# A change to a kernel

A Trainium2 kernel in raw Bass. Each change is traced through the code before it is run; then its result is given, and at the end why.

## The inputs

From the reference program:

~~~python
D_MODEL = 1024
BATCH = 1
SEQ = 512
DEPTH = 2
HEAD_DIM = 64
MIX_WIDTH = D_MODEL
HG_WIDTH = MIX_WIDTH // 4
S5_WIDTH = MIX_WIDTH // 4
ATTN_WIDTH = MIX_WIDTH - HG_WIDTH - S5_WIDTH
HG_HEADS = HG_WIDTH // HEAD_DIM
HG_CHUNK = 16
ATTN_HEADS = ATTN_WIDTH // HEAD_DIM
KV_HEADS = 2
KV_WIDTH = KV_HEADS * HEAD_DIM
Q_BLOCK = 128
ROPE_THETA = 10000.0
GRID_W = 64
S5_CH_PER_GROUP = 16
S5_GROUPS = S5_WIDTH // S5_CH_PER_GROUP
S5_STATE = 64
N_EXPERT_GROUPS = 4
EXPERTS_PER_GROUP = 8
N_EXPERTS = N_EXPERT_GROUPS * EXPERTS_PER_GROUP
TOP_K_IN_GROUP = 2
EXPERT_FF = D_MODEL // 2
MOE_BLOCK = 128
NORM_EPS = 1e-6
IN_SPLITS = (HG_WIDTH, HG_WIDTH, HG_WIDTH, HG_WIDTH, HG_WIDTH, ATTN_WIDTH, KV_WIDTH, KV_WIDTH, S5_WIDTH)
IN_WIDTH = sum(IN_SPLITS)
IN_OFFSETS = tuple(sum(IN_SPLITS[:i + 1]) for i in range(len(IN_SPLITS) - 1))
kernel_name = "hybrid_hgrn2_gqa_s5_hmoe_encoder"
~~~

The reference program's inputs, by name, type and shape:

~~~text
x: float32 [1, 512, 1024]
norm1_g: float32 [2, 1024]
w_in: float32 [2, 1024, 2304]
hgrn_lower_bounds: float32 [2, 2, 256]
hgrn_norm_g: float32 [2, 64]
attn_q_norm_g: float32 [2, 64]
attn_k_norm_g: float32 [2, 64]
s5_a_re: float32 [2, 2, 16, 64]
s5_a_im: float32 [2, 2, 16, 64]
s5_log_dt: float32 [2, 2, 16]
s5_b_re: float32 [2, 2, 16, 64, 16]
s5_b_im: float32 [2, 2, 16, 64, 16]
s5_c_re: float32 [2, 2, 16, 16, 64]
s5_c_im: float32 [2, 2, 16, 16, 64]
s5_d: float32 [2, 256]
s5_w_glu: float32 [2, 256, 256]
s5_b_glu: float32 [2, 256]
w_out: float32 [2, 1024, 1024]
norm2_g: float32 [2, 1024]
router_group_w: float32 [2, 1024, 4]
router_group_b: float32 [2, 4]
router_expert_w: float32 [2, 1024, 32]
router_expert_b: float32 [2, 32]
expert_w_gate: float32 [2, 32, 1024, 512]
expert_w_up: float32 [2, 32, 1024, 512]
expert_w_down: float32 [2, 32, 512, 1024]
final_norm_g: float32 [1024]
~~~

## The kernel

This version passes the check below. Parts that the changes do not touch are left out, as marked.

~~~python
from contextlib import ExitStack
import numpy as np
import concourse.bass as bass
from concourse import mybir
F32 = mybir.dt.float32
I32 = mybir.dt.int32
ALU = mybir.AluOpType
ACT = mybir.ActivationFunctionType
AX = mybir.AxisListType
P = 128
D = 1024
T = 512
L = 2
NB = T // P
KT = D // P
HD = 64
# ... lines 17 to 26 left out
NK = T // SC
NPOW = SC + 1
NE = 32
EG = 4
EPG = NE // EG
FF = 512
FT = FF // P
CAP = 64
GRP = 4
WIN = 96
GC = GRP // 2 * WIN
# ... lines 38 to 45 left out
RW = EG + NE
EPS = 1e-6
SCALE = HD ** -0.5
BIG = 1000.0
NEG = 1.0e30
TWO_PI = 2.0 * np.pi
ROUND = 12582912.0
FAR = 4096.0
def _cols(spec):
    at, out = 0, {}
# ... lines 56 to 65 left out
PACK, PACK_W = _cols([
# ... lines 67 to 71 left out
def trunk(nc, x_in, w_in, w_out, pack, s5p, gains, wg, wu, wd, consts, out):
    ctx = ExitStack()
    with ctx:
# ... lines 75 to 86 left out
        both_sb = sb("consts_and_pack_sb", [P, MIXER_AT + 7 * FF])
# ... lines 88 to 91 left out
        small = sb("small", [P, 64])
# ... lines 93 to 97 left out
        def cst(name):
            a, n = CONST[name]
            return C[:, a:a + n]
# ... lines 101 to 107 left out
        kept = hbuf[:, 0:4096].rearrange("p (b d) -> p b d", b=NB)
        hT = hbuf[:, 4096:8192].rearrange("p (k t) -> p k t", k=KT)
        def tile(buf, at, n=T):
            return buf[:, at:at + n]
        Z = [tile(raw, 512 * i) for i in range(HG)]
# ... lines 113 to 175 left out
        rt = [route[:, 160 * i:160 * i + 160] for i in range(12)]
        rlT = raw[:, 1024:1536]
        pick = raw[:, 0:NB * GC].rearrange("p (b s) -> p b s", b=NB)
        slot_ids = raw[:, 768:768 + GC]
        squares = [raw[:, at:at + D] for at in (2048, 4096, 5120, 6144)]
        second = hbuf[:, 6144:6144 + NB * GC].rearrange("p (b s) -> p b s", b=NB)
# ... lines 182 to 198 left out
        banks = ctx.enter_context(nc.psum_tensor("bank", [P, 8, 512], F32))
        pb = [banks[:, i, :] for i in range(8)]
# ... lines 201 to 210 left out
        mean_sq, rms, rstd = small[:, 36:40], small[:, 44:48], small[:, 40:44]
        def load_w_in(sp, layer, i):
            width = 4096 if i < 4 else 2048
            sp.dma_start(ring[:, i, 0:width], w_in[layer, :, 4096 * i:4096 * i + width]).then_inc(s_win[i], 16)
        names = dict(
# ... lines 216 to 221 left out
            h_k="DVE: k of a head", h_l="ACT: log of the forget gates of a head", h_c="DVE: those summed along chunks",
            h_f="ACT: decay and its inverse of a head", head="DVE: decayed q, k of a head",
            r_sq="ACT: rope squares", r_y="DVE: rope gained tile", r_pe="PE: rope sums",
            r_ln="ACT: rope log mean squares", r_rs="ACT: rope rstd", r_done="DVE: rope tile done",
            ke_t="PE: k_end transposed", ke_e="ACT: k_end^T evacuated", hs_pe="PE: HGRN scores",
            hs_m="DVE: HGRN scores masked", kv="PE: chunk k v of a head",
            kv_e="ACT: chunk k v evacuated, after the decay rows", state="DVE: chunk states",
            ho="PE: HGRN outputs of a pair of heads", ho_s="ACT: HGRN output of a pair, its squares",
            ho_m="PE: HGRN square sums", ho_r="ACT: HGRN logarithms of both pairs, then rstd of each", o_a="DVE: o_a of a pair",
            qk="PE: attention scores", mx="DVE: row maxima",
            ex="ACT: probabilities", pn="DVE: inverse sums of a unit", pt="PE: probabilities transposed",
            pt_e="ACT: transposed probabilities evacuated", pv="PE: attention output of a unit, inverse sums by row",
            pn_e="DVE: inverse sums by row evacuated", o_b="DVE: o_b of a unit", u5="u stored, loaded by chunk, then S5 chunk matrix loaded",
            ang="Pool: S5 angles, denominators",
            bc="Pool: S5 Bt^T, forward Ct, backward Ct, decay rows", tab="Pool: S5 rotations for 32 chunks, then for all",
            kp="PE: S5 kernels of a direction", ke="S5 kernels evacuated", kdiag="DVE: S5 kernel diagonal",
            bt="PE: Bt of a bank", bt_e="ACT: odd banks of Bt evacuated",
            bt_v="DVE: even banks of Bt evacuated",
            xin="PE: S5 chunk inputs of a quarter", xr="DVE: sine, cosine parts of a quarter", xw="PE: sine parts with halves swapped",
            z="DVE: S5 quarters scanned",
            zs="PE: S5 states swapped", xs="DVE: S5 states", y5="PE: S5 outputs", y5_e="ACT: S5 outputs, first half",
# ... lines 243 to 252 stand in the diff
            gu="PE: gate and up", ee="ACT: tanh(gate/2)", ec="DVE: up to tanh(gate/2) read", hid="DVE: hidden rows", ht="PE: hidden transposed", ht_e="DVE: hidden^T evacuated",
            dn="PE: down", ye="ACT: expert rows evacuated", cb="PE: weighted selections turned, rows combined",
            cv="DVE: weighted selections built, those evacuated", moe="DVE: MoE residual, at last the final rows of a block")
        BY_LAYER = ("xp", "xp_e", "gu", "ee", "ec", "hid", "ht", "ht_e", "dn", "ye", "oh", "oc",
# ... lines 257 to 268 stand in the diff
        slot_even = [sem(f"slot{i}") for i in range(3)]
        slot_third = [sem(f"slot{i}") for i in range(6, 9)]
        tenth = [sem("tenth_slot"), sem("eleventh_slot")]
        slots = [slot_even + [sem(f"slot{i}_{j}") for i in range(3, 6)] + slot_third + tenth for j in range(L)]
        y_out = [sem(f"y_rows{i}_stored") for i in range(2)]
        STORED = 16 * LATE // 2
        def of_layer(layer):
            return sems[layer], lambda name: PER_LAYER[name] * layer if name not in BY_LAYER else 0
        def x_ready(engine, layer, b):
            if layer == 0:
                engine.wait_ge(s_x[b], 16)
            else:
                engine.wait_ge(shared["moe"], PER_LAYER["moe"] * (layer - 1) + COMPLETE[b])
# ... lines 282 to 287 left out
        def linker(engine, semaphore, first):
            at = [first]
            def link(ins):
                at[0] += 1
                ins.then_inc(semaphore, 1)
                engine.wait_ge(semaphore, at[0])
# ... lines 294 to 302 left out
        def weights(i):
            width = 512 if i < 4 else 256
# ... lines 305 to 319 left out
        def up_loaded(e, layer):
            mine = [i for i in range(NE) if up_slot(i) == up_slot(e)]
            before = 1 if up_slot(e) == 4 else len(mine) * layer
            return (32 if up_slot(e) == 10 else 16) * (before + mine.index(e) + 1)
        def gate_loaded(e, layer):
            mine = [i for i in range(NE) if gate_slot(i) == gate_slot(e)]
            before = 0 if gate_slot(e) == 3 else len(mine) * layer
            return (32 if gate_slot(e) == 9 else 16) * (before + mine.index(e) + 1)
        def loaded(slot_, e, layer):
            before = (1 if slot_ in (4, 5) else 0) if 3 <= slot_ < 6 else len(range(slot_ // 3, NE, 3)) * layer
# ... lines 330 to 358 left out
        O_BANK, M_BANK = pb[7], (pb[4], pb[5])
        S_BANK, T_BANK, A_BANK = (0, 2), 4, (pb[6], pb[7])
        n_sb = [ring[:, 1, 3584 + P * i:3712 + P * i] for i in range(2)]
        def sync_program(sp, layer):
# ... lines 363 to 383 left out
            sp.wait_ge(s["kdiag"], on("kdiag") + 1)
            for t in range(SC):
                rows = slice(C5 * t, C5 * t + C5)
# ... lines 387 to 407 left out
            sp.dma_start(slot_tile[8], wd[base + 2]).then_inc(slot[8], 16)
            sp.wait_ge(s["y5"], on("y5") + 1)
            sp.dma_start(ring[:, 0, :], wg[base]).then_inc(slot[0], 16)
            sp.dma_start(ring[:, 1, :], wu[base]).then_inc(slot[1], 16)
            sp.dma_start(ring[:, 2, :], wd[base]).then_inc(slot[2], 16)
            sp.dma_start(ring[:, 3, :], wg[layer * NE + 1]).then_inc(slot[3], 16)
            sp.wait_ge(s["o_c"], on("o_c") + 2)
            sp.dma_start(slot_tile[7], wu[base + 2]).then_inc(slot[7], 16)
            sp.wait_ge(s["wo"], on("wo") + 4 * NB)
            sp.dma_start(ring[:, 4, :], wu[base + 1]).then_inc(slot[4], 16)
            sp.dma_start(ring[:, 5, :], wd[base + 1]).then_inc(slot[5], 16)
            sp.dma_start(slot_tile[6], wg[base + 2]).then_inc(slot[6], 16)
# ... lines 420 to 426 stand in the diff
                sp.dma_start(slot_tile[3 * (e % 3) + 2], wd[base + e]).then_inc(slot[3 * (e % 3) + 2], 16)
            for e in range(3, NE):
                sp.wait_ge(s["gu"], e - 2)
                if e + 1 < FOUR_GATES + 3:
                    gate_weights(e + 1)
                elif e >= FOUR_GATES + 3:
                    gate_weights(e)
                if e + 1 < FOUR_UPS + 3:
                    up_weights(e + 1)
                elif e >= FOUR_UPS + 3:
                    up_weights(e)
                if e >= 4:
# ... lines 439 to 451 left out
            sp.wait_ge(s["dest"], on("dest") + 2)
# ... lines 453 to 463 left out
            if layer < L - 1:
                sp.wait_ge(s["dn"], all_done)
                sp.wait_ge(s["moe"], on("moe") + MOE)
# ... lines 467 to 470 left out
        def tensor_program(pe, layer):
            s, on = of_layer(layer)
            slot = slots[layer]
            mm, tr = nc.tensor.matmul, nc.tensor.transpose
            def keep_running(n, bank, to, moving):
                for _ in range(n):
                    mm(pb[bank][:, to], ident, moving, start=True, stop=True)
            def rope(j):
# ... lines 479 to 484 left out
                mm(R_BANK[:, :], cst("head_ones"), rope_sq[j % 2], start=True, stop=True).then_inc(s["r_pe"], 1)
# ... lines 486 to 496 left out
            def group(n):
# ... lines 498 to 522 left out
            def hgrn_scores(hh):
                pe.wait_ge(s["head"], on("head") + hh + 1)
# ... lines 525 to 565 left out
            def scores(u):
                pair, b = divmod(u, NB)
# ... lines 568 to 642 left out
            def projected(n, tiles, bank):
                b, half = divmod(n, 2)
# ... lines 645 to 667 left out
            def bt_turned(q):
# ... lines 669 to 671 left out
                last.then_inc(s["bt"], 1)
            def kernels(way):
                zero_power, i0, Ct = ((SC - 1, 0, Ct_f), (0, 1, Ct_b))[way]
                pe.wait_ge(s["res"], on("res") + way + 1)
# ... lines 676 to 680 left out
                last.then_inc(s["kp"], 1)
# ... lines 682 to 690 left out
            def chunk_inputs(q):
# ... lines 692 to 703 left out
                last.then_inc(s["xin"], 1)
            def sine_parts(q):
                pe.wait_ge(s["xr"], on("xr") + 2 * q + 1)
                mm(X_BANK[q][1][:, :], cst("half_swap"), flat(T2[:, 8 * q:8 * q + 8, :]),
                   start=True, stop=True).then_inc(s["xw"], 1)
# ... lines 709 to 719 left out
            for q in range(4):
                pe.wait_ge(s["z"], on("z") + max(q + 1, 2 + q // 2))
                mm(pb[q][:, :], cst("half_swap"), flat(T2[:, 8 * q:8 * q + 8, :]),
                   start=True, stop=True).then_inc(s["zs"], 1)
            early(4)
            pe.wait_ge(s["u5"], on("u5") + 32 + 16 * SC + 16 * (2 * SC - 1))
            pe.wait_ge(s["xs"], on("xs") + 1)
            for i in range(G5 // 2):
                for part in range(3):
                    for tile_ in range(2):
                        g = i + G5 // 2 * tile_
                        left = (U5[:, g, :], S5[:, g, :], S5[:, G5 + g, :])[part]
# ... lines 732 to 735 left out
            last.then_inc(s["y5"], 1)
            pe.wait_ge(s["y5_e"], on("y5_e") + 1)
            pe.wait_ge(s["y5_v"], on("y5_v") + 1)
            for t in range(SC):
                last = tr(pb[t // 4][:, P * (t % 4):P * (t % 4) + P], Y5[:, t, :, :].rearrange("p g c -> p (g c)"), ident)
            last.then_inc(s["yt"], 1)
            early(5)
            early(6)
            pe.wait_ge(s["z5"], on("z5") + 2)
            for m in range(2):
                for k in range(2):
                    last = mm(pb[m][:, :], pcol("w_glu")[:, 256 * k + P * m:256 * k + P * m + P], yT[k],
                              start=(k == 0), stop=(k == 1))
                last.then_inc(s["glu"], 1)
            early(7)
            pe.wait_ge(s["o_c"], on("o_c") + 2)
            def final(n):
                if n >= 2:
                    pe.wait_ge(s["res"], on("res") + 2 * NB + n - 1)
                projected(n, range(6, KT), pb[n % 2])
            def features(b):
                pe.wait_ge(s["res"], on("res") + 2 * NB + 2 * b + 2)
# ... lines 758 to 766 stand in the diff
                if b == 0:
                    pe.wait_ge(s["lb"], on("lb") + 2)
                for k in range(KT):
                    at = HD * (k % 2)
                    last = mm(pb[3 - b % 2][at:at + HD, P * b:P * b + P], router_w[:, RW * k:RW * k + HD],
                              hT[:, k, P * b:P * b + P], start=(k < 2), stop=(k >= KT - 2))
                last.then_inc(s["rlT"], 1)
            final(0)
            final(1)
            final(2)
            features(0)
            final(3)
            router(0)
            final(4)
            features(1)
            final(5)
            router(1)
# ... lines 784 to 808 stand in the diff
                    for k in range(KT):
                        last = mm(pb[k // 4][:, WIN * (k % 4):WIN * (k % 4) + WIN], x[:, b, P * k:P * k + P],
                                  pick[:, b, 0:WIN], start=(b == 0 and k % 4 == 0),
                                  stop=(b == NB - 1 and k % 4 == 3))
                        if b == NB - 1 and k % 4 == 3:
                            last.then_inc(s["xp"], 1)
            def pick_half(n):
                pe.wait_ge(s["oh"], 2 * NB)
                pe.wait_ge(s["xp_e"], n - 1)
                for i in range(4):
                    k = 4 * (n - 2) + i
                    for b in range(NB):
                        last = mm(pb[n % 2][:, WIN * i:WIN * i + WIN], x[:, b, P * k:P * k + P], pick[:, b, WIN:2 * WIN],
                                  start=(b == 0), stop=(b == NB - 1))
                last.then_inc(s["xp"], 1)
            def pick_part(n):
                group, part = divmod(n, GRP)
                if group == 0:
                    pick_half(n)
                    return
                pe.wait_ge(s["oh"], NB * (group + 2))
# ... lines 830 to 845 left out
            def gate_up(e):
                at = WIN * (e % GRP // 2) + (WIN - CAP) * (e % 2)
# ... lines 848 to 857 left out
            def hidden(e):
# ... lines 859 to 861 left out
                else:
                    pe.wait_ge(s["res"], on("res") + 4 * NB)
# ... lines 864 to 892 left out
            for e in range(NE):
# ... lines 894 to 909 left out
                if e == COUNTED:
                    pe.wait_ge(s["dest"], on("dest") + 2)
# ... lines 912 to 971 left out
        def scalar_program(act, layer):
            s, on = of_layer(layer)
            A = nc.scalar.activation
            link = linker(act, s["act"], on("act"))
            eps = cst("eps")
            def evacuate(n):
# ... lines 978 to 982 left out
                to, of = evac_views(n)
# ... lines 984 to 1002 left out
            def gate_sigmoids():
                act.wait_ge(s["h_e"], on("h_e") + HG)
                for hh in range(HG):
                    ins = A(h_s[hh], Z[hh], ACT.Ln, bias=1.0)
# ... lines 1007 to 1065 left out
            def pair_out(p):
                act.wait_ge(s["ho"], on("ho") + p + 1)
                A(o_rs[p], O_BANK[:, :], ACT.Square)
                A(o_sb[p], O_BANK[:, :], ACT.Copy).then_inc(s["ho_s"], 1)
            def head_rstd():
                for p in range(2):
                    act.wait_ge(s["ho_m"], on("ho_m") + p + 1)
                    ins = A(o_rs[p], M_BANK[p][:, :], ACT.Ln, bias=eps, scale=1.0 / HD)
                ins.then_inc(s["ho_r"], 1)
# ... lines 1075 to 1108 left out
            def probs(u):
                act.wait_ge(s["mx"], on("mx") + u + 1)
                if u >= 2:
                    act.wait_ge(s["pt"], on("pt") + u - 1)
                for i in range(2):
                    ins = A(p_sb[u % 2][:, i, :], pb[S_BANK[u % 2] + i][:, :], ACT.Exp, bias=p_bias[u % 2][:, i:i + 1],
                            accum_out=p_sum[u % 2][:, i:i + 1])
                ins.then_inc(s["ex"], 1)
# ... lines 1117 to 1120 left out
            for u in range(NU):
                act.wait_ge(s["pt"], on("pt") + u + 1)
                if u >= 2:
                    act.wait_ge(s["pv"], on("pv") + u - 1)
                A(pT_sb[u % 2], banks[:, T_BANK:T_BANK + 2, :], ACT.Copy).then_inc(s["pt_e"], 1)
                if u + 2 < NU:
                    probs(u + 2)
            def kernels(way):
                act.wait_ge(s["kp"], on("kp") + way + 1)
                for j in range(4):
                    to = (Kf, Kb)[way][:, j::4, :, :].rearrange("p g i c -> p g (i c)")
                    A(to, pb[6 + way][32 * j:32 * j + C5, :].rearrange("p (g m) -> p g m", g=4),
                      ACT.Copy).then_inc(s["ke"], 1)
            def turned_bank(q):
                act.wait_ge(s["bt"], on("bt") + q + 1)
                A(flat(Bt[:, 4 * q:4 * q + 4, :]), pb[q % 6][:, :], ACT.Copy).then_inc(s["bt_e"], 1)
# ... lines 1137 to 1142 left out
            act.wait_ge(s["y5"], on("y5") + 1)
            A(Y5[:, :, 0:4, :].rearrange("p t g c -> p g t c"),
              pb[4][:, :].rearrange("p (g t c) -> p g t c", g=4, t=SC), ACT.Copy).then_inc(s["y5_e"], 1)
            for i in range(2):
                act.wait_ge(s["ge"], on("ge") + i + 1)
                A(gt[i], gt[i], ACT.Tanh, scale=float(np.sqrt(2.0 / np.pi))).then_inc(s["gx"], 1)
            for i in range(2):
                act.wait_ge(s["glu"], on("glu") + i + 1)
                A(gt[i], pb[i][:, :], ACT.Tanh, scale=1.0, bias=small[:, 56 + i:57 + i]).then_inc(s["gx"], 1)
            A(small[:, 63:64], eps, ACT.Sqrt)
            def square(b):
                act.wait_ge(s["res"], on("res") + 2 * NB + 2 * b + 2)
                return A(squares[b], x[:, b, :], ACT.Square, accum_out=mean_sq[:, b:b + 1])
            def features(b):
                act.wait_ge(s["h2t"], on("h2t") + b + 1)
                A(hT[:, 4:8, P * b:P * b + P], pb[5 + 2 * (b % 2)][:, :].rearrange("p (k t) -> p k t", k=4),
                  ACT.Copy).then_inc(s["h2_a"], 1)
            def router(b):
                act.wait_ge(s["rlT"], on("rlT") + b + 1)
                A(rlT[:, P * b:P * b + P], pb[3 - b % 2][:, P * b:P * b + P], ACT.Copy).then_inc(s["rlT_e"], 1)
            square(0)
            features(0)
            square(1)
            router(0)
            features(1)
# ... lines 1168 to 1181 stand in the diff
                act.wait_ge(s["xp"], n + 1)
                if group >= 2:
                    act.wait_ge(s["gu"], GRP * (group - 1))
                if group == 0:
                    half, at = divmod(part, 2)
                    for i in range(4):
                        k = 4 * at + i
                        ins = A(xT[0][:, k, WIN * half:WIN * half + WIN], pb[n % 2][:, WIN * i:WIN * i + WIN], ACT.Copy,
                                scale=gain2[:, k:k + 1])
                    ins.then_inc(s["xp_e"], 1)
                    return
                for i in range(2):
                    k = 2 * part + i
                    ins = A(xT[group % 2][:, k, :], pb[n % 2][:, GC * i:GC * i + GC], ACT.Copy, scale=gain2[:, k:k + 1])
                ins.then_inc(s["xp_e"], 1)
# ... lines 1197 to 1201 left out
            def rows(e):
# ... lines 1203 to 1206 left out
                A(y_sb[par], pb[5 + par][:, :], ACT.Copy, scale=0.5).then_inc(s["ye"], 1)
# ... lines 1208 to 1210 left out
            for e in range(NE):
# ... lines 1212 to 1218 left out
                if e == NE - 1:
                    act.wait_ge(s["hid"], NE)
                    for j in range(2):
                        i = NB * j + NB - 1
                        A(gate_diag[j], ident, ACT.Copy, scale=gate_w[:, i:i + 1]).then_inc(s["xp_e"], 1)
# ... lines 1224 to 1227 left out
                if e == KEPT_AT:
                    act.wait_ge(s["gu"], KEPT_AT + 1)
                    for b in range(NB):
                        A(kept[:, b, :], x[:, b, :], ACT.Copy, scale=rstd[:, b:b + 1]).then_inc(s["kept"], 1)
                if e == COUNTED:
                    act.wait_ge(s["dest"], on("dest") + 2)
                    n_over = act.value_load(over_i[0:1, NOVER:NOVER + 1], min_val=0, max_val=NOVER)
            with act.If(n_over > 0):
                with act.Fori(0, n_over) as i:
                    act.wait_ge(s["xp"], act.snap(i + NE + 1))
                    act.wait_ge(s["gu"], act.snap(i + NE))
                    for k in range(KT):
                        ins = A(xT[1][:, k, 0:CAP], pb[1][:, CAP * k:CAP * k + CAP], ACT.Copy, scale=gain2[:, k:k + 1])
                    ins.then_inc(s["xp_e"], 1)
# ... lines 1242 to 1246 left out
                    A(y_sb[1], pb[6][:, :], ACT.Copy, scale=0.5).then_inc(s["ye"], 1)
# ... lines 1248 to 1250 left out
        def vector_program(dve, layer):
            s, on = of_layer(layer)
            V = nc.vector
            TS, TT, STT = V.tensor_scalar, V.tensor_tensor, V.scalar_tensor_tensor
            link = linker(dve, s["dve"], on("dve"))
            def evacuate(n):
                dve.wait_ge(s["pe"], on("pe") + n + 1)
                to, of = evac_views(n)
                if 8 <= n < 12:
                    TS(to, of, -69.0, None, ALU.max).then_inc(s["ev_d"], 1)
                else:
                    V.tensor_copy(to, of).then_inc(s["ev_d"], 1)
            dve.wait_ge(s_pack, 16 * layer + 16)
            for n in range(0, KT, 2):
                dve.wait_ge(s["pe"], on("pe") + n + 1)
                TS(hT[:, n, :], pb[n][:, :], pcol("norm1_g")[:, n:n + 1], None, ALU.mult).then_inc(s["ev_d"], 1)
            lb = pcol("lb").rearrange("p (l h) -> p l h", l=L)
            link(TT(lbs[:, 8:12], lb[:, 0, :], lb[:, 1, :], ALU.max))
            for j in range(L):
                ins = TT(lbs[:, 4 * j:4 * j + 4], lb[:, j, :], lbs[:, 8:12], ALU.subtract)
            ins.then_inc(s["lb"], 1)
# ... lines 1272 to 1281 left out
            TT(w_r, w_r, pcol("norm2_g")[:, :, None].broadcast_to([P, KT, RW]), ALU.mult).then_inc(s["lb"], 1)
# ... lines 1283 to 1301 left out
            def gate_sum(hh):
                dve.wait_ge(s["h_l"], on("h_l") + hh + 1)
                dve.wait_ge(s["h_k"], on("h_k") + hh + 1)
                to, of, mask = h_s[hh], h_l[hh], cst("chunk_on")
# ... lines 1306 to 1361 left out
            def states(hh):
# ... lines 1363 to 1370 left out
                for at in range(0, n, SCAN):
# ... lines 1372 to 1374 left out
                    ins = V.tensor_tensor_scan(out=st[HD:P, w][:, ::-1], data0=dec[HD:P, ::-1], data1=kv[HD:P, w][:, ::-1],
# ... lines 1376 to 1404 left out
            def row_max(u):
# ... lines 1406 to 1408 left out
                at = S_BANK[u % 2]
# ... lines 1410 to 1414 left out
            def unit_out(u):
                pair, b = divmod(u, NB)
# ... lines 1417 to 1423 left out
            for u in range(NU):
# ... lines 1425 to 1427 left out
                V.reciprocal(p_inv[u % 2], p_sum[u % 2]).then_inc(s["pn"], 1)
# ... lines 1429 to 1435 left out
            def residual(n, bank, done):
                b, half = divmod(n, 2)
                dve.wait_ge(s["wo"], on("wo") + done)
                xs = x[:, b, 512 * half:512 * half + 512]
                TT(xs, xs, bank[:, :], ALU.add).then_inc(s["res"], 1)
# ... lines 1441 to 1445 left out
            for q in range(0, 8, 2):
                dve.wait_ge(s["bt"], on("bt") + q + 1)
                V.tensor_copy(flat(Bt[:, 4 * q:4 * q + 4, :]), pb[q % 6][:, :]).then_inc(s["bt_v"], 1)
            dve.wait_ge(s["bt"], on("bt") + 8)
            dve.wait_ge(s["kp"], on("kp") + 2)
            dve.wait_ge(s["tab"], on("tab") + 2)
            def rotated(q):
                r = slice(8 * q, 8 * q + 8)
                dve.wait_ge(s["xin"], on("xin") + q + 1)
# ... lines 1455 to 1457 left out
            def scanned(q):
                r = slice(8 * q, 8 * q + 8)
                dve.wait_ge(s["xr"], on("xr") + 2 * q + 2)
                dve.wait_ge(s["xw"], on("xw") + q + 1)
# ... lines 1462 to 1466 left out
                if q == 0:
                    dve.wait_ge(s["ke"], on("ke") + 8)
                    diag_f, diag_b = Kf[:, :, 0, :], Kb[:, :, SC - 1, :]
                    TT(diag_f, diag_f, diag_b, ALU.add).then_inc(s["kdiag"], 1)
# ... lines 1471 to 1484 left out
            for q in range(4):
                r = slice(8 * q, 8 * q + 8)
                dve.wait_ge(s["zs"], on("zs") + q + 1)
                link(TT(T2[:, r, :], pb[q][:, :].rearrange("p (d k) -> p d k", d=8), sinT[:, r, :], ALU.mult))
                to = S5[:, r, 1:NK] if q < 2 else S5[:, r, NK - 2::-1]
                ins = TT(to, T1[:, r, 0:NK - 1], T2[:, r, 0:NK - 1], ALU.subtract)
            ins.then_inc(s["xs"], 1)
            early(4)
            dve.wait_ge(s["y5"], on("y5") + 1)
            V.tensor_copy(Y5[:, :, 4:8, :].rearrange("p t g c -> p g t c"),
                          pb[5][:, :].rearrange("p (g t c) -> p g t c", g=4, t=SC)).then_inc(s["y5_v"], 1)
            dve.wait_ge(s["yt"], on("yt") + 1)
            for m in range(2):
                z, t = yT[m], gt[m]
                for half in range(2):
# ... lines 1500 to 1502 left out
                    ins = STT(out=t3(z), in0=t3(uT[m]), scalar=pcol("s5_d")[:, m:m + 1], in1=y, op0=ALU.mult, op1=ALU.add)
# ... lines 1504 to 1506 left out
                TT(t, t, z, ALU.mult).then_inc(s["ge"], 1)
            dve.wait_ge(s["ge"], on("ge") + 2)
            for m in range(2):
                ins = TS(yT[m], yT[m], 0.25, None, ALU.mult)
            link(ins)
            early(5)
            for m in range(2):
                dve.wait_ge(s["gx"], on("gx") + m + 1)
                STT(out=yT[m], in0=gt[m], scalar=1.0, in1=yT[m], op0=ALU.add, op1=ALU.mult).then_inc(s["z5"], 1)
            early(6)
            for m in range(2):
                z, t = yT[m], gt[m]
                dve.wait_ge(s["gx"], on("gx") + m + 3)
                dve.wait_ge(s["z5"], on("z5") + 2)
                STT(out=uT[m].rearrange("p (k t) -> p t k", t=SC), in0=t.rearrange("p (t k) -> p t k", t=SC), scalar=1.0,
                    in1=z.rearrange("p (t k) -> p t k", t=SC), op0=ALU.add, op1=ALU.mult).then_inc(s["o_c"], 1)
            early(7)
            def features(b):
                dve.wait_ge(s["h2t"], on("h2t") + b + 1)
                V.tensor_copy(hT[:, 0:4, P * b:P * b + P],
                              pb[4 + 2 * (b % 2)][:, :].rearrange("p (k t) -> p k t", k=4)).then_inc(s["h2_d"], 1)
            for n in range(2 * NB):
                residual(n, pb[n % 2], 2 * NB + n + 1)
# ... lines 1530 to 1542 stand in the diff
                return ap[:, :, None].broadcast_to([P, NB, n])
# ... lines 1544 to 1557 stand in the diff
                link(TT(hot, hot, per_block(ids, n), ALU.mult))
                link(V.tensor_reduce(out=first, in_=hot, axis=AX.X, op=ALU.min))
# ... lines 1560 to 1575 stand in the diff
            by_block = lambda ap: ap.rearrange("p (j b) -> p j b", j=2)
            hots, mine = both(4), both(6)
# ... lines 1578 to 1619 stand in the diff
                ids = slot_ids[:, 0:GC]
                for b in range(NB):
                    ins = TS(pick[:, b, :], ids, rel_at[:, b:b + 1], None, ALU.is_equal)
                link(ins)
                for b in range(NB):
                    ins = STT(out=pick[:, b, :], in0=ids, scalar=rel_at[:, NB + b:NB + b + 1], in1=pick[:, b, :],
                              op0=ALU.is_equal, op1=ALU.add)
# ... lines 1627 to 1633 stand in the diff
            link(TT(bump, bump, rows_all, ALU.add))
            link(TS(bump, bump, float(LATE * CAP), None, ALU.min))
            V.tensor_copy(dest_i[:, :], bump).then_inc(s["dest"], 1)
            dve.wait_ge(s["gx2"], on("gx2") + 1)
            link(V.tensor_reduce(out=col[3], in_=g_rel, axis=AX.X, op=ALU.add))
            link(V.reciprocal(col[3], col[3]))
            dve.wait_ge(s["sx"], on("sx") + 1)
            link(TS(col[4], small[:, 32:36], 1.0, None, ALU.add))
            link(V.reciprocal(col[4], col[4]))
            link(TT(gate_w[:, 0:NB], col[4], col[3], ALU.mult))
            link(TT(gate_w[:, NB:2 * NB], gate_w[:, 0:NB], small[:, 32:36], ALU.mult))
            ext, run, base = rt[10][:, 32:64], rt[10][:, 64:96], rt[10][:, 96:128]
            many = route[:, 1760:1760 + NMORE * NE].rearrange("p (e m) -> p e m", m=NMORE)
            beyond = rt[8][:, 0:NE]
            link(TT(beyond, cnt, cap, ALU.subtract))
            link(TT(many, beyond[:, :, None].broadcast_to([P, NE, NMORE]),
                    cst("chunk_end")[:, None, :].broadcast_to([P, NE, NMORE]), ALU.is_gt))
            link(V.tensor_reduce(out=ext, in_=many, axis=AX.X, op=ALU.add))
            link(V.tensor_tensor_scan(out=run, data0=cst("one"), data1=ext, initial=0.0,
# ... lines 1653 to 1670 left out
            V.tensor_copy(over_i[:, NOVER:NOVER + 1], run[:, NE - 1:NE]).then_inc(s["dest"], 1)
            def hidden_of(par, done):
                top, bottom = pb[2 + par][0:CAP, :], pb[2 + par][CAP:P, :]
                STT(out=e_s, in0=e_e, scalar=1.0, in1=top, op0=ALU.add, op1=ALU.mult).then_inc(s["ec"], 1)
# ... lines 1675 to 1686 left out
            def weigh(slots, at):
                for b in range(NB):
                    for j, to in enumerate((weighted, weighted_t)):
                        i = NB * j + b
                        ins = TS(to[:, b, :].rearrange("p (o s) -> p o s", o=2), slots[:, None, :].broadcast_to([P, 2, CAP]),
# ... lines 1692 to 1701 left out
            def gathered_rows(b):
                dve.wait_ge(s_rows[b], 32 * layer + 32)
                for j in range(2):
                    if j:
                        dve.wait_ge(s["moe"], on("moe") + GATHERED[b])
                    i = NB * j + b
                    STT(out=x[:, b, :], in0=gathered[2 * b + j], scalar=gate_w[:, i:i + 1], in1=x[:, b, :],
                        op0=ALU.mult, op1=ALU.add).then_inc(s["moe"], 1)
                dve.wait_ge(s["moe"], on("moe") + GATHERED[b] + 1)
# ... lines 1711 to 1713 left out
            def combined(b):
                dve.wait_ge(s["cb"], b + 3)
                add_block(b).then_inc(s["moe"], 1)
# ... lines 1717 to 1743 left out
            with dve.If(n_over > 0):
                dve.wait_ge(s["moe"], on("moe") + MOE)
                with dve.Fori(0, n_over) as i:
# ... lines 1747 to 1766 left out
                    for b in range(NB):
                        ins = add_block(b)
                    ins.then_inc(s["oc"], 2)
                    dve.wait_ge(s["oc"], dve.snap(i * 4 + 4))
        def pool_program(pool, layer):
            s, on = of_layer(layer)
            G = nc.gpsimd
            TS, TT = G.tensor_scalar, G.tensor_tensor
# ... lines 1775 to 1808 left out
            def turns(n):
# ... lines 1810 to 1817 left out
                ins = TT(sinT[:, :, hi], sinT[:, :, hi], t, ALU.add)
# ... lines 1819 to 1883 left out
            def times(to, dg, i0, n, down_, pr, pi, vr, vi, tmp_):
# ... lines 1885 to 2015 left out
def kernel(**inputs):
# ... lines 2017 to 2021 left out
    head = lambda at, i: np.arange(at + HD * i, at + HD * i + HD)
# ... lines 2023 to 2030 left out
    def put(name, value):
        at, n = PACK[name]
# ... lines 2033 to 2048 left out
    both = lambda v: np.concatenate([v, v], axis=1)
# ... lines 2050 to 2053 left out
    def put5(name, value):
        at, n = S5P[name]
# ... lines 2056 to 2073 left out
~~~

## The check

Each version is built for the chip and then run in the instruction-level simulator with its race detector on. The run must end, and the outputs must be finite and agree with the reference within bounds. A version can fail by a data race, a semaphore race, a deadlock, NaN or inf, wrong values, a read of memory that it has not written, or a refusal by the build. The simulator fills memory that was never written with NaN and refuses most reads of bytes that still belong to an earlier tile.

## Change 1, to the kernel above

~~~diff
--- before.py
+++ after.py
@@ -243,10 +243,10 @@
             y5_v="DVE: S5 outputs, second half", yt="PE: S5 outputs feature-major", ge="DVE: gelu argument", gx="ACT: gelu, then GLU tanh", z5="DVE: gelu",
             glu="PE: GLU products", o_c="DVE: o_c of a tile",
             wo="PE: output projection groups", res="DVE: residual added", rms2="ACT: norm 2 root mean squares",
-            kept="ACT: rows of x times inverse root mean squares kept for overflow blocks", h2t="PE: x^T of a block",
+            kept="ACT: rows of x times inverse root mean squares kept for overflow blocks", h2t="PE: x^T of a block, of the last one in halves",
             h2_d="DVE: x^T of a block, first half evacuated", h2_a="ACT: second half evacuated",
-            rlT="PE: router products of a block", rlT_e="ACT: those evacuated", rl="PE: router products by token", gs="DVE: group logits less maximum", gx2="ACT: group exp",
-            sel="DVE: first expert selected, second, difference of both", sx="ACT: exp of the second's difference", cnt="PE: positions and counts",
+            rlT="PE: router products of a block", rlT_e="ACT: those evacuated", rl="PE: router products of a block by token", gs="DVE: group logits less maximum", gx2="ACT: group exp",
+            sel="DVE: both experts selected, difference of their logits", sx="ACT: exp of the second's difference", cnt="PE: positions and counts",
             dest="DVE: destinations, then weights and overflow blocks", oc="DVE: selection chain",
             oh="DVE: selection matrix of a group of experts",
             xp="PE: two tiles of a group's tokens, feature-major", xp_e="ACT: those evacuated, at last the diagonals of two weights of the last block",
@@ -257,12 +257,12 @@
                     "cb", "cv")
         PER_LAYER = dict(
             u5=400, s5p=16, s5b=16, pe=26, ke_t=4, hs_pe=4, kv=4, r_pe=5, ho=2, qk=16, ho_m=2,
-            pt=16, pv=16, wo=16, bt=8, kp=2, xin=4, xw=4, zs=4, y5=1, yt=1, glu=2, h2t=4, rlT=4, rl=1, cnt=1,
+            pt=16, pv=16, wo=16, bt=8, kp=2, xin=4, xw=4, zs=4, y5=1, yt=1, glu=2, h2t=5, rlT=4, rl=4, cnt=1,
             ev_a=17, prep=3, h_e=4, act=2, h_s=4, sig_e=4, h_l=4, h_f=4, q_copy=8, r_sq=5, ke_e=4,
             kv_e=4, r_ln=5, r_rs=5, ho_s=2, ex=16, ho_r=3, pt_e=16, bt_e=4, ke=8, y5_e=1, gx=4, h2_a=4,
             rlT_e=4, rms2=1, gx2=1, sx=1, ev_d=9, dve=160, lb=3, h_k=4, q_silu=4, h_c=4, head=4, r_y=5, hs_m=4,
             r_done=5, state=4, mx=16, pn=16, o_a=2, pn_e=16, o_b=16, res=16, bt_v=4, xr=8, z=4,
-            kdiag=1, xs=1, y5_v=1, ge=2, z5=2, o_c=2, h2_d=4, kept=4, sel=3, gs=1, dest=2, moe=10, h=4, pool=154,
+            kdiag=1, xs=1, y5_v=1, ge=2, z5=2, o_c=2, h2_d=4, kept=4, sel=2, gs=1, dest=2, moe=10, h=4, pool=154,
             ang=2, tab=2, bc=4)
         shared = {k: sem(f"s_{k}") for k in names if k not in BY_LAYER}
         sems = [{**shared, **{k: sem(f"s_{k}_{j}") for k in BY_LAYER}} for j in range(L)]
@@ -420,7 +420,7 @@
             sp.wait_ge(s["rms2"], on("rms2") + 1)
             sp.wait_ge(s["rlT"], on("rlT") + NB)
             gate_weights(3)
-            sp.wait_ge(s["oh"], 1)
+            sp.wait_ge(s["oh"], NB + 1)
             up_weights(3)
             def down_weights(e):
                 sp.wait_ge(s["dn"], e - 2)
@@ -758,9 +758,15 @@
                 if b >= 2:
                     pe.wait_ge(s["h2_d"], on("h2_d") + b - 1)
                     pe.wait_ge(s["h2_a"], on("h2_a") + b - 1)
-                for k in range(KT):
+                turned_tiles(b, range(KT))
+            def turned_tiles(b, tiles):
+                for k in tiles:
                     last = tr(pb[4 + 2 * (b % 2) + k // 4][:, P * (k % 4):P * (k % 4) + P], x[:, b, P * k:P * k + P], ident)
                 last.then_inc(s["h2t"], 1)
+            def by_token(b):
+                pe.wait_ge(s["rlT_e"], on("rlT_e") + b + 1)
+                mm(pb[b // 2][:, HD * b:HD * b + RW], rlT[:, P * b:P * b + P], cst("fold"),
+                   start=True, stop=True).then_inc(s["rl"], 1)
             def router(b):
                 pe.wait_ge(s["h2_d"], on("h2_d") + b + 1)
                 pe.wait_ge(s["h2_a"], on("h2_a") + b + 1)
@@ -784,25 +790,29 @@
             final(6)
             features(2)
             final(7)
-            features(3)
+            last_block = NB - 1
+            pe.wait_ge(s["res"], on("res") + 2 * NB + 2 * last_block + 1)
+            pe.wait_ge(s["h2_d"], on("h2_d") + last_block - 1)
+            pe.wait_ge(s["h2_a"], on("h2_a") + last_block - 1)
+            turned_tiles(last_block, range(4))
+            by_token(0)
+            by_token(1)
+            pe.wait_ge(s["res"], on("res") + 2 * NB + 2 * last_block + 2)
+            turned_tiles(last_block, range(4, KT))
             router(2)
             router(3)
-            for b in range(NB):
-                pe.wait_ge(s["rlT_e"], on("rlT_e") + b + 1)
-                last = mm(pb[0][:, HD * b:HD * b + RW], rlT[:, P * b:P * b + P], cst("fold"), start=True, stop=True)
-            last.then_inc(s["rl"], 1)
-            keep_running(3, 5, slice(0, T), x[:, 0, 0:T])
-            for j in range(2):
-                pe.wait_ge(s["sel"], on("sel") + j + 1)
-                hot = rt[4 + j][:, 0:NB * NE].rearrange("p (b e) -> p b e", b=NB)
-                width = P if j else P + NE
-                mm(pb[7][:, 0:width], cst("before"), rt[4 + j][:, 0:width], start=(j == 0), stop=False)
-                for c in range(NB):
-                    last = mm(pb[7][:, NE * (c + 1):P + NE].rearrange("p (b e) -> p b e", e=NE), cst("ones"),
-                              hot[:, c, :][:, None, :].broadcast_to([P, NB - c, NE]),
-                              start=False, stop=(j == 1 and c == NB - 1))
+            by_token(2)
+            by_token(3)
+            keep_running(4, 5, slice(0, T), x[:, 0, 0:T])
+            pe.wait_ge(s["sel"], on("sel") + 1)
+            hot = rt[8][:, 0:NB * NE].rearrange("p (b e) -> p b e", b=NB)
+            mm(pb[7][:, 0:P + NE], cst("before"), rt[8][:, 0:P + NE], start=True, stop=False)
+            for c in range(NB):
+                last = mm(pb[7][:, NE * (c + 1):P + NE].rearrange("p (b e) -> p b e", e=NE), cst("ones"),
+                          hot[:, c, :][:, None, :].broadcast_to([P, NB - c, NE]),
+                          start=False, stop=(c == NB - 1))
             last.then_inc(s["cnt"], 1)
-            keep_running(3, 5, slice(0, T), x[:, 0, 0:T])
+            keep_running(2, 5, slice(0, T), x[:, 0, 0:T])
             def pick_block_by_block():
                 for b in range(NB):
                     pe.wait_ge(s["oh"], b + 1)
@@ -1168,14 +1178,15 @@
             square(2)
             router(1)
             features(2)
+            act.wait_ge(s["h2t"], on("h2t") + NB)
+            A(hT[:, 0:4, P * 3:P * 4], pb[6][:, :].rearrange("p (k t) -> p k t", k=4), ACT.Copy).then_inc(s["h2_a"], 1)
             link(square(3))
             A(rms, mean_sq, ACT.Sqrt, bias=eps, scale=1.0 / D).then_inc(s["rms2"], 1)
-            features(3)
             router(2)
             router(3)
             act.wait_ge(s["gs"], on("gs") + 1)
             A(rt[1][:, 0:16], rt[1][:, 0:16], ACT.Exp).then_inc(s["gx2"], 1)
-            act.wait_ge(s["sel"], on("sel") + 3)
+            act.wait_ge(s["sel"], on("sel") + 2)
             A(small[:, 32:36], small[:, 28:32], ACT.Exp).then_inc(s["sx"], 1)
             def picked(n):
                 group, part = divmod(n, GRP)
@@ -1530,13 +1541,17 @@
                 if n in (2, 4, 6):
                     features(n // 2 - 1)
             cap = rt[10][:, 0:NE]
+            dve.wait_ge(s["h2t"], on("h2t") + NB + 1)
+            V.tensor_copy(hT[:, 4:8, P * 3:P * 4], pb[7][:, :].rearrange("p (k t) -> p k t", k=4)).then_inc(s["h2_d"], 1)
             for i in range(GC // CAP):
                 TS(slot_ids[:, CAP * i:CAP * i + CAP], cst("slot_id"), float(CAP * i), None, ALU.add)
-            features(3)
             dve.wait_ge(s["rms2"], on("rms2") + 1)
-            V.memset(rt[4][:, P:P + NE], 0.0)
-            V.memset(cap, float(CAP))
-            link(V.reciprocal(rstd, rms))
+            V.reciprocal(rstd, rms)
+            from_right = rt[11][:, 0:WIN]
+            TS(from_right[:, 0:CAP], cst("slot_id"), -1.0, float(WIN - 1), ALU.mult, ALU.add)
+            TS(from_right[:, CAP:WIN], cst("slot_id")[:, 0:WIN - CAP], -1.0, float(WIN - 1 - CAP), ALU.mult, ALU.add)
+            V.memset(rt[8][:, P:P + NE], 0.0)
+            link(V.memset(cap, float(CAP)))
             def v3(i, n):
                 return rt[i][:, 0:NB * n].rearrange("p (b e) -> p b e", b=NB)
             def bc(ap, n):
@@ -1544,14 +1559,16 @@
             def per_block(ap, n):
                 return ap[:, None, :].broadcast_to([P, NB, n])
             logits = v3(0, RW)
-            dve.wait_ge(s["rl"], on("rl") + 1)
             for b in range(NB):
-                ins = STT(out=logits[:, b, :], in0=pb[0][:, HD * b:HD * b + RW], scalar=rstd[:, b:b + 1],
+                if b % 2 == 0:
+                    dve.wait_ge(s["rl"], on("rl") + b + 2)
+                ins = STT(out=logits[:, b, :], in0=pb[b // 2][:, HD * b:HD * b + RW], scalar=rstd[:, b:b + 1],
                           in1=pcol("router_b"), op0=ALU.mult, op1=ALU.add)
             link(ins)
             g_log, e_log = logits[:, :, 0:EG], logits[:, :, EG:RW]
-            g_rel, g_hot, e_in, hot1, hot2, e_tmp = v3(1, EG), v3(2, EG), v3(3, NE), v3(4, NE), v3(5, NE), v3(6, NE)
-            e_msk = v3(7, NE)
+            g_rel, g_hot, e_tmp = v3(1, EG), v3(2, EG), v3(6, NE)
+            in_group, left, first8, second8, both8 = (
+                rt[3][:, 32 * i:32 * i + 32].rearrange("p (b e) -> p b e", b=NB) for i in range(5))
             col = [rt[9][:, 4 * i:4 * i + 4] for i in range(10)]
             def first_of(hot, values, top, ids, n, first):
                 link(TT(hot, values, bc(top, n), ALU.is_equal))
@@ -1560,16 +1577,20 @@
                 return TT(hot, per_block(ids, n), bc(first, n), ALU.is_equal)
             link(V.reduce_max(col[0], g_log, AX.X))
             link(first_of(g_hot, g_log, col[0], cst("group_id"), EG, col[9]))
-            link(TS(rt[2][:, 0:NB * EG], rt[2][:, 0:NB * EG], 1.0, NEG, ALU.subtract, ALU.mult))
             grp = lambda ap: ap.rearrange("p b (g e) -> p b g e", g=EG)
-            link(TT(grp(e_in), grp(e_log), g_hot[:, :, :, None].broadcast_to([P, NB, EG, EPG]), ALU.add))
-            link(V.reduce_max(col[1], e_in, AX.X))
-            first_of(hot1, e_in, col[1], cst("expert_id"), NE, col[7]).then_inc(s["sel"], 1)
-            dve.wait_ge(s["sel"], on("sel") + 1)
-            link(STT(out=rt[7][:, 0:NB * NE], in0=rt[4][:, 0:NB * NE], scalar=-2.0 * NEG, in1=rt[3][:, 0:NB * NE],
-                     op0=ALU.mult, op1=ALU.add))
-            link(V.reduce_max(col[2], e_msk, AX.X))
-            first_of(hot2, e_msk, col[2], cst("expert_id"), NE, col[8]).then_inc(s["sel"], 1)
+            chosen = g_hot[:, :, :, None].broadcast_to([P, NB, EG, EPG])
+            every = lambda ap: ap[:, :, None, :].broadcast_to([P, NB, EG, EPG])
+            ids8 = cst("expert_id")[:, 0:EPG]
+            link(TT(grp(e_tmp), grp(e_log), chosen, ALU.mult))
+            link(V.tensor_reduce(out=in_group, in_=e_tmp.rearrange("p b (g e) -> p b e g", g=EG), axis=AX.X, op=ALU.add))
+            link(V.reduce_max(col[1], in_group, AX.X))
+            link(first_of(first8, in_group, col[1], ids8, EPG, col[7]))
+            link(STT(out=left, in0=first8, scalar=-NEG, in1=in_group, op0=ALU.mult, op1=ALU.add))
+            link(V.reduce_max(col[2], left, AX.X))
+            link(first_of(second8, left, col[2], ids8, EPG, col[8]))
+            link(TT(both8, first8, second8, ALU.add))
+            counted = rt[8][:, 0:NB * NE].rearrange("p (b e) -> p b e", b=NB)
+            TT(grp(counted), chosen, every(both8), ALU.mult).then_inc(s["sel"], 1)
             TT(small[:, 28:32], col[2], col[1], ALU.subtract).then_inc(s["sel"], 1)
             TT(g_rel, g_log, bc(col[0], EG), ALU.subtract).then_inc(s["gs"], 1)
             both = lambda i: route[:, 160 * i:160 * i + 320].rearrange("p (j w) -> p j w", j=2)[:, :, 0:NB * NE]
@@ -1578,42 +1599,52 @@
             mine4 = mine.rearrange("p j (b e) -> p j b e", b=NB)
             place, first_row, bump, odd, at_row, shift, way = (rt[9][:, c:c + 8] for c in (20, 28, 40, 48, 56, 64, 72))
             rel_all, rows_all = small[:, 0:2 * NB], rt[9][:, 80:88]
-            dve.wait_ge(s["sel"], on("sel") + 2)
-            TS(first_row, first_row, BIG, None, ALU.add)
+            pos = pb[7][:, 0:NB * NE]
+            cnt = pb[7][:, P:P + NE]
+            per_expert = lambda ap: ap.rearrange("p (b e) -> p b e", b=NB)
+            pair = lambda at: rt[1][:, at:at + 2 * NB].rearrange("p (b e) -> p b e", b=NB)
+            no_room, not_mine, at_pair = pair(32), pair(48), pair(64)
+            dve.wait_ge(s["sel"], on("sel") + 1)
+            TS(not_mine, counted[:, :, 0:2], 0.0, None, ALU.is_equal)
+            for j, choice in enumerate((first8, second8)):
+                TT(rt[4 + j][:, 0:NB * NE].rearrange("p (b g e) -> p b g e", b=NB, g=EG), chosen, every(choice), ALU.mult)
+            group_row = rt[1][:, 80:84]
+            link(TS(group_row, col[9], float(EPG), float(EPG) * BIG + BIG, ALU.mult, ALU.add))
+            link(TT(by_block(first_row), by_block(first_row), group_row[:, None, :].broadcast_to([P, 2, NB]), ALU.add))
+            dve.wait_ge(s["cnt"], on("cnt") + 1)
+            link(TS(cap[:, 1::2], cnt[:, 0::2], float(CAP), -1.0, ALU.min, ALU.mult))
+            link(TS(cap[:, 1::2], cap[:, 1::2], float(WIN), float(CAP), ALU.add, ALU.min))
+            link(TT(no_room, per_expert(pos)[:, :, 0:2], per_block(cap[:, 0:2], 2), ALU.is_ge))
+            link(TT(no_room, no_room, not_mine, ALU.max))
+            link(STT(out=at_pair, in0=no_room, scalar=FAR, in1=per_expert(pos)[:, :, 0:2], op0=ALU.mult, op1=ALU.add))
+            def first_selection(half, ids, of):
+                w = slice(WIN * half, WIN * half + WIN)
+                def both_choices(b):
+                    TS(pick[:, b, w], ids[0], of[0][:, b:b + 1], rstd[:, b:b + 1], ALU.is_equal, ALU.mult)
+                    link(TS(second[:, b, w], ids[1], of[1][:, b:b + 1], rstd[:, b:b + 1], ALU.is_equal, ALU.mult))
+                both_choices(0)
+                for b in range(NB):
+                    if b + 1 < NB:
+                        both_choices(b + 1)
+                    TT(pick[:, b, w], pick[:, b, w], second[:, b, w], ALU.add).then_inc(s["oh"], 1)
+            first_selection(0, (slot_ids[:, 0:WIN], from_right), (at_pair[:, :, 0], at_pair[:, :, 1]))
+            full, held = rt[8][:, 0:NB * NE], rt[3][:, 0:NB * NE]
+            TT(per_expert(full), per_expert(pos), per_block(cap, NE), ALU.is_ge)
             link(TT(mine4, hots.rearrange("p j (b e) -> p j b e", b=NB),
                     cst("odd")[:, None, None, :].broadcast_to([P, 2, NB, NE]), ALU.mult))
+            STT(out=held, in0=full, scalar=FAR, in1=pos, op0=ALU.mult, op1=ALU.add)
             link(V.tensor_reduce(out=by_block(odd), in_=mine4, axis=AX.X, op=ALU.add))
+            link(TT(mine, held[:, None, :].broadcast_to([P, 2, NB * NE]), hots, ALU.mult))
             TS(way, odd, -2.0, 1.0, ALU.mult, ALU.add)
             link(TT(shift, first_row, odd, ALU.add))
             link(TS(at_row, shift, float(WIN // 2), None, ALU.mult))
             link(TT(at_row, at_row, odd, ALU.subtract))
-            link(TS(shift, shift, float(CAP - WIN // 2), None, ALU.mult))
-            dve.wait_ge(s["cnt"], on("cnt") + 1)
-            pos = pb[7][:, 0:NB * NE]
-            cnt = pb[7][:, P:P + NE]
-            full, held = rt[8][:, 0:NB * NE], rt[3][:, 0:NB * NE]
-            per_expert = lambda ap: ap.rearrange("p (b e) -> p b e", b=NB)
-            link(TS(cap[:, 1::2], cnt[:, 0::2], float(CAP), -1.0, ALU.min, ALU.mult))
-            link(TS(cap[:, 1::2], cap[:, 1::2], float(WIN), float(CAP), ALU.add, ALU.min))
-            link(TT(per_expert(full), per_expert(pos), per_block(cap, NE), ALU.is_ge))
-            link(STT(out=held, in0=full, scalar=FAR, in1=pos, op0=ALU.mult, op1=ALU.add))
-            link(TT(mine, held[:, None, :].broadcast_to([P, 2, NB * NE]), hots, ALU.mult))
+            TS(shift, shift, float(CAP - WIN // 2), None, ALU.mult)
             link(V.tensor_reduce(out=by_block(place), in_=mine4, axis=AX.X, op=ALU.add))
             link(TT(rel_all, place, way, ALU.mult))
             link(TT(rel_all, rel_all, at_row, ALU.add))
-            def first_selection():
-                of = small[:, 0:2 * NB]
-                for half in range(2):
-                    w = slice(WIN * half, WIN * half + WIN)
-                    def both_choices(b):
-                        TS(pick[:, b, w], slot_ids[:, w], of[:, b:b + 1], rstd[:, b:b + 1], ALU.is_equal, ALU.mult)
-                        link(TS(second[:, b, w], slot_ids[:, w], of[:, NB + b:NB + b + 1], rstd[:, b:b + 1],
-                                ALU.is_equal, ALU.mult))
-                    both_choices(0)
-                    for b in range(NB):
-                        if b + 1 < NB:
-                            both_choices(b + 1)
-                        TT(pick[:, b, w], pick[:, b, w], second[:, b, w], ALU.add).then_inc(s["oh"], 1)
+            upper = slot_ids[:, WIN:2 * WIN]
+            first_selection(1, (upper, upper), (small[:, 0:NB], small[:, NB:2 * NB]))
             def selection(group):
                 link(TS(rel_at, small[:, 0:2 * NB], -float(GC * group), None, ALU.add))
                 dve.wait_ge(s["xp"], GRP * group)
@@ -1627,7 +1658,6 @@
                 link(ins)
                 for b in range(NB):
                     TS(pick[:, b, :], pick[:, b, :], rstd[:, b:b + 1], None, ALU.mult).then_inc(s["oh"], 1)
-            first_selection()
             TS(bump, place, FAR, 2.0 * FAR, ALU.is_ge, ALU.mult)
             link(TT(rows_all, rel_all, shift, ALU.add))
             TS(rel_late, rows_all, -float(CAP * LATE), None, ALU.add)
~~~

### Trace

1. Hunks in order.
 - Names: comments only.
 - `PER_LAYER`: h2t 4→5, rl 1→4, sel 3→2. `dve=160` and `act=2` stay.
 - SP: `up_weights(3)` waits for oh 5 instead of 1.
 - PE helpers: `turned_tiles` (banks 4 to 7) and `by_token` (bank `b // 2`, rl).
 - PE main line: block 3 is transposed in halves (banks 6, 7), and one counting pass reads rt[8] into bank 7.
 - ACT: bank 6 of block 3 goes to hT[0:4] (h2_a), and the sel wait becomes 2.
 - DVE: bank 7 goes to hT[4:8] (h2_d); `from_right` goes in rt[11]; the zeros move to rt[8].
 - DVE selection: eight-wide choices in rt[3], `counted` in rt[8].
 - DVE positions: `at_pair` in rt[1]; `first_selection` is split in two; several `link` calls move, appear or go.

2. Counts of named semaphores. h2t: `features(0..2)` give 3, `turned_tiles(last_block, range(4))` gives 4, and the second half gives 5. That matches h2t=5. rl: four `by_token` calls match 4. sel: `counted` and the logit difference make 2. h2_a: three `features` and the new copy make 4. h2_d: n=2, 4, 6 and the new copy make 4. ACT's links in the hunks stay at one (`link(square(3))`). These close.

3. Is block 3's transpose safe in banks 6 and 7? Block 1 used both. PE waits h2_d ≥ 2 and h2_a ≥ 2, so both banks have been evacuated. The first half reads x[:, 3, 0:512], written by residual 6, and the wait is res+2NB+7. The second half waits +8. ACT reads bank 6 after h2t 4 while PE writes bank 7. DVE reads bank 7 after h2t 5. The Trainium skill has bank × quadrant collisions, and these are different banks. Closed.

4. `by_token(0)` and `(1)` write bank 0. Its last reader is residual 6, and res+2NB+7 has been awaited. `by_token(2)` and `(3)` write bank 1, last read by residual 7, awaited at +8. DVE waits rl 2 for bank 0 and rl 4 for bank 1, so it reads bank 0 only after both writes there. Each `by_token` has `start=True`, but the groups are complete single matmuls, so cleared bits lose nothing. Closed.

5. Cycle check. PE's `by_token(1)` needs rlT_e 2. ACT's `router(1)` precedes `features(2)` and needs rlT 2, which PE issued earlier. ACT then needs h2t 4, which comes before `by_token` on PE. DVE needs h2t 5, which needs only res+8, already raised by DVE. `router(3)` needs h2_d 4 and h2_a 4, both independent of rlT 3. No cycle. SP's oh 5 is raised by the second `first_selection`, which has no printed wait on SP.

6. Arithmetic of the new selection. `e_tmp` holds logits times the group mask, and summing over g gives the chosen group's eight logits. `first_of` takes a minimum over products, so ids must be offset negatively. With group id g−1000, `group_row` = 8(g−1000)+9000 = 8g+1000, and adding e−1000 gives 8g+e. The constants' contents are left out, but the old `+BIG` agrees with that form. `from_right` is 95−j on both pieces (95−j, then 31−j′ for j′=j−64). That agrees with the old expert-1 row: 2·48−1−pos. Closed.

7. Buffers. `pair(32)`, `pair(48)`, `pair(64)` and 80:84 of rt[1] miss 0:16, which ACT exponentiates. `held` overwrites rt[3] only after both eight-wide choices have been expanded into rt[4], rt[5]. `full` overwrites rt[8] after the cnt wait, so PE has finished reading `counted`. `many` overwrites rt[11] after the last use of `from_right`. The zeros of rt[8][128:160] precede sel. Each new two-input instruction has at most one PSUM operand. Closed.

8. Bank 7 is now read by `full` and `held` after oh 4, when PE may proceed. Printed PE work after oh 4 is `pick_block_by_block`, in banks 0 and 1; `pick_half` waits for oh 8. Hidden-row work needs `hid`, queued later on DVE. No printed conflict.

9. Does the DVE link count still equal 160? The linker starts with `at = [first]`, where first is `on("dve")`, i.e. 160 × layer. Each call does `ins.then_inc(semaphore, 1)` and `engine.wait_ge(semaphore, at[0])`. "dve" is in `PER_LAYER`, not in `BY_LAYER`, so one semaphore runs through both layers and the per-layer number must be exact.
 - Setup: old `link(V.reciprocal(rstd, rms))`, new `link(V.memset(cap, ...))`. 1 against 1.
 - Choosing experts, after the unchanged group choice. `first_of` holds 3 links. Old: TS on rt[2], TT, reduce_max, 3, STT, reduce_max, 3 = 11. New: TT, tensor_reduce, reduce_max, 3+1, STT, reduce_max, 3+1, both8 = 14.
 - Positions. Old: mine4, odd, shift, at_row, at_row, shift, cap, cap, full, held, mine, place, rel_all, rel_all = 14; `first_selection` 2×4 = 8; total 22. New: group_row, first_row, cap, cap, no_room, no_room, at_pair = 7; selection 4; mine4, odd, mine, shift, at_row, at_row, place, rel_all, rel_all = 9; selection 4; total 24.
 The net change is +3 and +2, so +5, with `dve=160` unchanged.

10. Could the 160 be only a bound? With fewer than 160 links in layer 0, the first wait of layer 1, for 161, would never be met; with more, it would pass early. So the passing version has exactly 160, unless an unseen line tops the semaphore up. No printed line does so. The new version makes 165.

11. Consequence. Layer 0 runs from zero and its waits are exact. At layer 1 the semaphore stands at 165 while the linker asks for 161, 162 and so on. After k links are issued, the wait 160+k is met once link k−5 is done, so each link no longer waits for its own instruction. A chain such as `link(V.reduce_max(col[2], left, AX.X))` followed by `first_of(second8, left, col[2], ...)` reads unfinished results. The Trainium skill's VectorE page says the DRAIN does not make a same-engine read-after-write safe without a semaphore. This is unordered access to the same SBUF bytes; nothing blocks, since the count is too high rather than too low.

12. Weighing. Banks, cycles and arithmetic close in layer 0. The stale `dve=160` is the one fault and is met on every schedule in layer 1, as a data race before any wrong value is compared. The remaining doubt is the left-out lines, which could hold a top-up. Forecast: a data race among VectorE instructions in the second layer.

Verdict before the run: it fails with a data race (chance of passing: 17 in 100).

### Result

The version failed with a data race.

~~~text
RaceCondition: Single-core race (core 0)
READ(consts_and_pack_sb) without proper synchronization with prior op WRITE(consts_and_pack_sb) which is DVE instruction #620, but this READ is only synchronized with DVE instructions through #615.
Prior Instruction I-9346 : DVE TensorTensor out=[dt.float32@consts_and_pack_sb_set+2864:[[3904, 128], [1, 4]]] in=[dt.float32@consts_and_pack_sb_set+2880:[[3904, 128], [1, 4]], dt.float32@consts_and_pack_sb_set+2884:[[3904, 128], [1, 4]]] op=AluOpType.max  update:S[s_dve]++1
Current Instruction I-9348 : DVE TensorTensor wait:S[s_dve]>=161 out=[dt.float32@consts_and_pack_sb_set+2856:[[3904, 128], [1, 4]]] in=[dt.float32@consts_and_pack_sb_set+2880:[[3904, 128], [1, 4]], dt.float32@consts_and_pack_sb_set+2864:[[3904, 128], [1, 4]]] op=AluOpType.subtract 
~~~

## Trying a fix

Steps 9 to 11 found this. I-9346, `link` with `ALU.max`, is layer 1's first link and raises s_dve from 165 to 166. I-9348 subtracts on its result after a wait for only 161. `dve=160` must become 165.

~~~diff
--- before.py
+++ after.py
@@ -261,5 +261,5 @@
             ev_a=17, prep=3, h_e=4, act=2, h_s=4, sig_e=4, h_l=4, h_f=4, q_copy=8, r_sq=5, ke_e=4,
             kv_e=4, r_ln=5, r_rs=5, ho_s=2, ex=16, ho_r=3, pt_e=16, bt_e=4, ke=8, y5_e=1, gx=4, h2_a=4,
-            rlT_e=4, rms2=1, gx2=1, sx=1, ev_d=9, dve=160, lb=3, h_k=4, q_silu=4, h_c=4, head=4, r_y=5, hs_m=4,
+            rlT_e=4, rms2=1, gx2=1, sx=1, ev_d=9, dve=165, lb=3, h_k=4, q_silu=4, h_c=4, head=4, r_y=5, hs_m=4,
             r_done=5, state=4, mx=16, pn=16, o_a=2, pn_e=16, o_b=16, res=16, bt_v=4, xr=8, z=4,
             kdiag=1, xs=1, y5_v=1, ge=2, z5=2, o_c=2, h2_d=4, kept=4, sel=2, gs=1, dest=2, moe=10, h=4, pool=154,
~~~

With 165, layer 1 starts its link waits at 166, exactly after its own first increment, so every link again waits for its own instruction. An overcount would deadlock the first wait of layer 1, but the recount gives 11 to 14 and 22 to 24, five more. Layer 0 already ran with these waits exact. The remaining risk is a second fault in layer 1 or wrong values at the end, which the race hid. Chance of passing: 88 in 100.

The patched version passed the check.

The run confirms `dve=165` in the simulator, where the constant sets the count from which layer 1 starts; the patched version was not run on a chip. The patch cures the fault: each `link` of layer 1 again waits for its own instruction. It gives up no part of the change, and the printed code shows no other place to mend.

## Why change 1 failed

The rule, from `linker`, `on` and `BY_LAYER`: where both layers share one semaphore, its `PER_LAYER` number must equal the increments that a layer makes. Before the change 160 was that number, so each wait of layer 1 could be met only by its own link.

A chip could be harmed too: the Trainium skill's VectorE page measured stale reads between consecutive DVE operations without a semaphore and says the DRAIN does not protect them. On a chip: not run.

The trace in hindsight. The forecast was right, by the real cause. Step 9 decided it: 14 − 11 = 3 and 24 − 22 = 2, so 165, the constant of the patched version. Step 11's consequence holds; its example chain lies later in layer 1 than the reported pair, the `lbs` maximum and subtraction.

One false step: step 5's "which needs only res+8". On PE's queue h2t 5 also stands behind `by_token(0)` and `by_token(1)`, so it needs rlT_e 2 as well; that closes no cycle.

Step 6 guessed the group and expert ids, and step 10 relied on left-out lines holding no top-up. The patched version's pass bears out both in the simulator; steps 3 to 8 looked for other faults, and that run showed none.

To carry over. When a change adds or removes increments, such as `link` calls, on a semaphore that both layers share, recount them against the per-layer constant: a constant too small lets the next layer's waits pass on the earlier layer's increments, and one too large can leave them unmet.
